# Recurrence, attention, cross-attention and product-key expert routing over 256 tokens

A Trainium2 kernel in raw Bass, and a series of changes to it. Each change is traced through the code, then its result is given.

Tensor multiplies the activations of 256 tokens by weight units held in the two slots of `wsp`, whose high part comes from scalar and whose low part comes from vector or gpsimd, and accumulates in `acc`. Attention and cross-attention scores pass through `bank` and `pbuf`, where vector scales the exponentials in `normalise`. Routing then runs per head: `key_scores` on tensor, `key_rows` on scalar, and `route_part` and, per batch of heads, `gates` on vector, after which gpsimd scatters the gates into `wmap`. The key loop puts GELU scores into `act_w`, which `weigh` multiplies by blocks read back from `wmap` before the product with `v`. Counted semaphores order the engines, and `link` makes vector wait for its own last result.

## The inputs

The reference program's inputs, by name, type and shape:

~~~text
x: float32 [1, 256, 1024]
mem: float32 [1, 256, 1024]
ln_mix_g: float32 [1, 1024]
w_in: float32 [1, 1024, 2560]
conv_w: float32 [1, 4, 512]
conv_b: float32 [1, 512]
lru_wa: float32 [1, 8, 64, 64]
lru_ba: float32 [1, 512]
lru_wx: float32 [1, 8, 64, 64]
lru_bx: float32 [1, 512]
lru_lambda: float32 [1, 512]
gn_lru_g: float32 [1, 512]
gn_attn_g: float32 [1, 512]
w_out: float32 [1, 1024, 1024]
ln_cross_g: float32 [1, 1024]
ln_mem_g: float32 [1, 1024]
w_cq: float32 [1, 1024, 1024]
w_ck: float32 [1, 1024, 1024]
w_cv: float32 [1, 1024, 1024]
w_co: float32 [1, 1024, 1024]
ln_ffn_g: float32 [1, 1024]
peer_wq: float32 [1, 1024, 2048]
peer_subkeys: float32 [1, 8, 2, 128, 128]
peer_u: float32 [1, 16384, 1024]
peer_v: float32 [1, 16384, 1024]
ln_final_g: float32 [1024]
~~~

## The kernel

This version passes the check below. Parts that the changes do not touch are left out, as marked.

~~~python
from contextlib import ExitStack
import concourse.bass as bass
from concourse import mybir
F32 = mybir.dt.float32
F32R = mybir.dt.float32r
U32 = mybir.dt.uint32
ALU = mybir.AluOpType
ACT = mybir.ActivationFunctionType
X = mybir.AxisListType.X
XY = mybir.AxisListType.XY
ds = bass.ds
P = 128
T, D = 256, 1024
TT, DC = T // P, D // P
LC = 4
HEADS, DH = 8, 64
CHEADS, CDH = 4, 256
PH, TOPK, KEYS = 8, 16, 128
CONV = 4
EPS = 1e-6
NEG = -1e30
LOWEST = -3.0e38
WCOL = 256
PAR = {}
# ... lines 25 to 29 left out
NPAR = _at
UNITS = ([("w_in", WCOL * i, "cols") for i in range(8)] + [("w_in", WCOL * i, "rows") for i in range(8, 10)]
# ... lines 32 to 36 left out
NU = len(UNITS)
WRAW = 4
POOL_LOW = (U_CQ, U_PQ)
ACT_SCALED = ((2, 1), (3, 0))
DVE_EVAC = set(range(U_OUT, U_CV3)) | set(range(U_CO, U_PQ))
GRP = 4
NS = 32
DT = T - NS
HT = P - 2 * NS
OT = 32
NGRP = OT // GRP
WT = P + HT
NSD = NS * PH * TOPK // P
FMA0, NVG = 34, 3
NZERO = 6
WBK = 2
NWB = KEYS // WBK
SETS = ((0, 0, 64, 8), (0, 64, 64, 8), (1, 0, 32, 4), (1, 32, 32, 4))
BATCHES = ((0, 0, 1), (0, 1, 3), (0, 3, 5), (0, 5, PH), (1, 0, PH))
EARLY = 2
PARTS0 = 14
HALVES = 0
WEAVE = 92
ROUTE0 = 95
def build(nc, x, mem, par, wa, wx, w, keys_t, u_t, v, wmap, adump, xres, out):
    ctx = ExitStack()
    with ctx:
        base = 16512
        def at(name, off, shape, dt=F32):
            return nc.alloc_sbuf_tensor_at(name, [P] + shape, dt, offset=base + off)
        def sem(name):
            return ctx.enter_context(nc.semaphore(name))
        K = 1024
        act_s = at("act_s", 0, [KEYS, NS])
        act_w = at("act_w", 16 * K, [KEYS, DT])
        vg = at("vg", 0, [NVG, D])
        acc_s = at("acc_s", 12 * K, [D])
# ... lines 74 to 144 left out
        def flat(ap):
            return ap.rearrange("p a b -> p (a b)")
        bank = [ctx.enter_context(nc.psum_tensor(f"bank{i}", [P, 512], F32)) for i in range(4, 8)]
        acc = ctx.enter_context(nc.psum_tensor("acc", [P, 4, 512], F32))
        SS, RS = 0, 16
        ND = 32
        SP = 48
        QS = 96
        WARM = 104
        GS = 72
# ... lines 155 to 189 left out
        def pcol(name, c, n=1):
            o = PAR[name][0] + c
            return pars[:, o:o + n]
        def rows(ap):
            return ap.rearrange("(t p) d -> p t d", p=P)
        wd = {n: a.rearrange("(c p) n -> p c n", p=P) for n, a in w.items()}
        vd = v.rearrange("(i q j) d -> q i j d", i=KEYS, j=2)
        SCB, TRB, OUB = 0, 2, 3
# ... lines 198 to 202 left out
        def wevac(eng, u):
            if u in (U_CV3 - 1, U_PQ - 1):
                eng.wait_ge(s_res, TT if u < U_CQ else 2 * TT)
            elif u in DVE_EVAC:
                eng.wait_ge(s_wevd, sum(1 for k in DVE_EVAC - {U_CV3 - 1} if k <= u))
            else:
                eng.wait_ge(s_weva, sum(1 for k in range(u + 1) if k not in DVE_EVAC))
        def norm_count(n, t):
            return TT * n + t + 1 + (n > 1)
        def part_key(n):
            return -(-3 * (n - PARTS0 + 1) // 2) - 1
        def set_ranks(ap, k):
            o = PH * sum(nr for _, _, _, nr in SETS[:k])
            return ap[:, o:o + PH * SETS[k][3]].rearrange("p (h r) -> p h r", h=PH)
        def batch_key(b):
            t, h0, h1 = BATCHES[b]
            return part_key(4 * (PH * t + h1) - 1)
        def eslot(k, part, second):
            return (hl[:, 0], hl[:, 1], hl2, hl3v if second else hl3u)[k][:, part]
        wz = wmap.rearrange("(p a n) o -> p a (n o)", p=P, n=512)
        wm = wmap.rearrange("(i j t) o -> i j (t o)", i=KEYS, t=WT)
        def ubank(j):
            return bank[j % 4] if j < WEAVE else bank[j % 2]
        def group_token(g):
            return HT + OT - GRP * (g + 1)
        def wslots(p):
            return (whl if p % 4 < 2 else whl2)[:, 2 * (p % 2):2 * (p % 2) + 2]
        def fma_step(c):
            return FMA0 + c * (KEYS - 4 - FMA0) // NSD
        ones_sq = iota
        def vbank(c):
            return acc[:, c] if c < 4 else bank[c - 4]
        def placed(j):
            return GRP * max(0, min(NGRP, (j - ROUTE0) // 2 + 1))
        block = ctx.enter_context(nc.Block())
        @block.sync
        def _(sp):
# ... lines 240 to 244 left out
            def unit(u):
                name, c0, _ = UNITS[u]
                if u >= WRAW:
                    wsplit(sp, u - WRAW)
                sp.dma_start(wraw[:, u % WRAW], wd[name][:, :, c0:c0 + WCOL]).then_inc(s_wr[u % WRAW], 16)
# ... lines 250 to 269 left out
            sp.wait_ge(s_res, 2 * TT)
            sp.dma_start(rows(xres), xr[:]).then_inc(s_xd, 16)
            ad = adump.rearrange("(i j t) o -> i j (t o)", i=KEYS, t=NS)
            def dump(j0, j1):
                sp.wait_ge(s_ua, j1)
                sp.dma_start(ad[:, j0:j1], act_s[:, j0:j1]).then_inc(s_ad, 16)
            for j in range(4, KEYS):
# ... lines 277 to 282 left out
            for k in range(4):
                sp.wait_ge(s_ul, KEYS - 4 + k + 1)
                sp.dma_start(raw[:, k // 2, k % 2], vd[k // 2][:, k % 2]).then_inc(s_raw[k], 16)
            sp.wait_ge(s_rt, TT * PH)
            for k, (_, _, _, nr) in enumerate(SETS):
                sp.wait_ge(s_sca[k], 16 * nr * PH)
            def weights(p):
                if p >= 2:
                    sp.wait_ge(s_A, p - 1)
                sp.dma_start(wblk[:, p % 2], wm[:, WBK * p:WBK * p + WBK]).then_inc(s_wb[p % 2], 16)
            for p in range(4):
                weights(p)
# ... lines 295 to 307 left out
        def _(pool):
            nc.gpsimd.memset(bd[:].rearrange("p a b c -> p (a b c)"), 0.0).then_inc(s_const, 1)
            nc.gpsimd.memset(zeros[:], 0.0).then_inc(s_const, 1)
            nc.gpsimd.memset(ident[:], 0.0).then_inc(s_pool, 1)
            nc.gpsimd.memset(mask[:], 0.0).then_inc(s_pool, 1)
            pool.wait_ge(s_pool, 2)
            nc.gpsimd.affine_select(out=ident[:], in_=ident[:], compare_op=ALU.not_equal, fill=1.0, base=0,
                                    pattern=[[-1, P]], channel_multiplier=1).then_inc(s_const, 1)
# ... lines 316 to 319 left out
            nc.gpsimd.iota(iota[:], pattern=[[1, P]], base=0, channel_multiplier=0,
                           allow_small_or_imprecise_dtypes=True).then_inc(s_const, 1)
            nc.gpsimd.memset(ones[:], 1.0).then_inc(s_const, 1)
            for t in range(TT):
                nc.gpsimd.iota(tcol[:, t:t + 1], pattern=[[1, 1]], base=P * t, channel_multiplier=1,
                               allow_small_or_imprecise_dtypes=True).then_inc(s_const, 1)
            nc.gpsimd.memset(tcol[:, 3:4], EPS).then_inc(s_const, 1)
            nc.gpsimd.memset(cx[:, :, 0:CONV - 1], 0.0).then_inc(s_const, 1)
            def add(dst, src):
                return nc.gpsimd.tensor_tensor(dst, dst, src, ALU.add)
            pool.wait_ge(s_gss, 1)
            add(r_[:, 0], r_[:, 1]).then_inc(s_gad, 1)
            add(r_[:, 2], r_[:, 3]).then_inc(s_gad, 1)
            pool.wait_ge(s_gad, 2)
            add(r_[:, 0], r_[:, 2]).then_inc(s_gad, 1)
            for c in range(1, LC):
                pool.wait_ge(s_gss, 1 + c + 1)
                pool.wait_ge(s_gad, 2 + c)
                add(i_[:, 0], i_[:, c]).then_inc(s_gad, 1)
            for u in POOL_LOW:
                pool.wait_ge(s_wh, u + 1)
                nc.gpsimd.tensor_tensor(wsp[:, u % 2, 1], wraw[:, u % WRAW], wsp[:, u % 2, 0].bitcast(F32),
                                        ALU.subtract).then_inc(s_wlp, 1)
            pool.wait_ge(s_zero, 16 * NZERO)
            for b, (t, h0, h1) in enumerate(BATCHES):
                pool.wait_ge(s_gr, b + 1)
                for h in range(h0, h1):
                    for k in (2 * t, 2 * t + 1):
                        nr = SETS[k][3]
                        if h:
                            pool.wait_ge(s_sca[k], 16 * nr * h)
                        for r in range(nr):
                            nc.gpsimd.indirect_dma_start(
                                out=wmap, out_offset=bass.IndirectOffsetOnAxis(ap=set_ranks(widx, k)[:, h, r:r + 1], axis=0),
                                in_=set_ranks(gate, k)[:, h, r:r + 1], in_offset=None, compute_op=ALU.add).then_inc(s_sca[k], 16)
            def weigh(b, q):
                aw = act_w[:, ds(b * WBK, WBK), 0:WT]
                nc.gpsimd.tensor_tensor(aw, aw, wblk[:, q], ALU.mult).then_inc(s_A, 1)
            for p in range(4):
                pool.wait_ge(s_ua, WBK * p + WBK)
                pool.wait_ge(s_wb[p % 2], 16 * (p // 2 + 1))
                weigh(p, p % 2)
            pool.wait_ge(s_gm, NGRP)
            nc.gpsimd.memset(ones_sq[:], 1.0).then_inc(s_one, 1)
            pool.wait_ge(s_ad, 16 * 5)
            for c in range(NSD):
                nc.gpsimd.indirect_dma_start(out=aw_s[:, c:c + 1], out_offset=None, in_=adump,
                                             in_offset=bass.IndirectOffsetOnAxis(ap=idx_a[:, c:c + 1], axis=0)).then_inc(s_ag, 16)
            for c in range(NSD):
                if c >= NVG:
                    pool.wait_ge(s_fma, c - NVG + 1)
                nc.gpsimd.indirect_dma_start(out=vg[:, c % NVG], out_offset=None, in_=v,
                                             in_offset=bass.IndirectOffsetOnAxis(ap=idx_v[:, c:c + 1], axis=0)).then_inc(s_vg[c % NVG], 16)
        @block.scalar
        def _(act):
            def w_high(u):
                act.wait_ge(s_wr[u % WRAW], 16 * (u // WRAW + 1))
                if u >= 2:
                    act.wait_ge(s_wmm, u - 1)
                nc.scalar.activation(wsp[:, u % 2, 0], wraw[:, u % WRAW], ACT.Copy).then_inc(s_wh, 1)
            def unit(u):
                if u + 2 < NU:
                    w_high(u + 2)
                if u not in DVE_EVAC:
                    take_out(u)
            def take_out(u):
                act.wait_ge(s_wmm, u + 1)
                dst = unit_dst(u)
                for k in range(2):
                    last = nc.scalar.activation(dst(k), acc[:, 2 * (u % 2) + k, 0:WCOL], ACT.Copy)
                last.then_inc(s_weva, 1)
            def warm_sqrt():
                nc.scalar.activation(stat[:, WARM + 1:WARM + 2], stat[:, WARM:WARM + 1], ACT.Sqrt)
            def tile_deviation(n, t):
                act.wait_ge(s_var, norm_count(n, t))
                nc.scalar.activation(stat[:, RS + 2 * n + t:RS + 2 * n + t + 1], stat[:, SS + 2 * n + t:SS + 2 * n + t + 1],
                                     ACT.Sqrt).then_inc(s_std, 1)
            def squares(n, t, src, junk):
                nc.scalar.activation(junk[:, t], src[:, t], ACT.Square,
                                     accum_out=stat[:, SS + 2 * n + t:SS + 2 * n + t + 1]).then_inc(s_sq, 1)
            def split0(c0, c1):
                return nc.scalar.activation(wsp[:, 0, 0, c0:c1], wraw[:, 0, c0:c1], ACT.Copy)
# ... lines 402 to 408 left out
                def cols(dst, u0):
                    return lambda k: dst[:, 2 * (u - u0) + k]
                def token_rows(dst, u0):
                    return lambda k: dst[:, k, WCOL * (u - u0):WCOL * (u - u0) + WCOL]
# ... lines 413 to 466 left out
            def group_high(c):
                src, gain = (a_, "gn_lru") if c < LC else (ya, "gn_attn")
                nc.scalar.activation(mixt[:, c, 0], src[:, c % LC], ACT.Copy, scale=pcol(gain, c % LC)).then_inc(s_gh, 1)
# ... lines 470 to 485 left out
            def head_group(c):
                act.wait_ge(s_pve, 2 * c + 2)
                group_high(LC + c)
                nc.scalar.activation(i_[:, c], ya[:, c], ACT.Square).then_inc(s_gss, 1)
# ... lines 490 to 509 left out
                def quarter(t, q):
                    c = QS + 4 * t + q
                    return nc.scalar.activation(xs[:, t, WCOL * q:WCOL * q + WCOL], xr[:, t, WCOL * q:WCOL * q + WCOL],
                                                ACT.Square, accum_out=stat[:, c:c + 1])
# ... lines 514 to 538 left out
            def cross_exp(h):
                n = HEADS + h
                softmax_exp(n, CDH ** -0.5, (T, T), bank[SCB + n % 2])
            def cross_out(h):
                act.wait_ge(s_pv, HEADS + h + 1)
                nc.scalar.activation(oct_[:, 2 * h:2 * h + 2, 0], bank[OUB][:].rearrange("p (c t) -> p c t", c=2),
                                     ACT.Copy).then_inc(s_gh, 1)
# ... lines 546 to 564 left out
            sr = srow[:].rearrange("p (t h) a k -> p t h (a k)", t=TT)
            def key_rows(h):
                act.wait_ge(s_ks, h + 1)
                nc.scalar.activation(sr[:, :, h], bank[h % 4][:].rearrange("p (t n) -> p t n", t=TT), ACT.Copy).then_inc(s_ke, 1)
            def gate_exp(b):
                t, h0, h1 = BATCHES[b]
                act.wait_ge(s_rt, PH * t + h1)
                ex = krow[:, t, 2, TOPK * h0:TOPK * h1]
                nc.scalar.activation(ex, ex, ACT.Exp).then_inc(s_ge, 1)
            def split_high(k, landed, free, ready, second=False):
                if landed is not None:
                    act.wait_ge(s_raw[k], landed)
                if free is not None:
                    act.wait_ge(*free)
                nc.scalar.activation(eslot(k, 0, second), raw[:, k // 2, k % 2], ACT.Copy).then_inc(ready, 1)
            def gelu(j):
                act.wait_ge(s_um, j + 1)
                n = placed(j)
                nc.scalar.activation(act_w[:, j, 0:DT - n], ubank(j)[:, 0:DT - n], ACT.Gelu)
                if n:
                    if j >= ROUTE0 + 2:
                        act.wait_ge(s_fx, j - ROUTE0 - 1)
                    nc.scalar.activation(late[:, j % 2, 0:n], ubank(j)[:, DT - n:DT], ACT.Gelu)
                nc.scalar.activation(act_s[:, j], ubank(j)[:, DT:T], ACT.Gelu).then_inc(s_ua, 1)
            def onehots_j(g):
                t0, slot = group_token(g) - HT, g % 2
                if g >= 2:
                    act.wait_ge(s_gm, g - 1)
                for k in range(GRP):
                    last = nc.scalar.activation(oh_j[:, slot, k], iota[:], ACT.Square, scale=-1.0,
                                                bias=kt3[:, 1, t0 + k:t0 + k + 1])
                last.then_inc(s_ojq, 1)
                act.wait_ge(s_ojq, g + 1)
                nc.scalar.activation(oh_j[:, slot], oh_j[:, slot], ACT.Relu, scale=-1.0, bias=ones[:, 0:1]).then_inc(s_oja, 1)
            for u in range(U_PQ, NU):
                take_out(u)
                if u + 2 < NU:
                    w_high(u + 2)
                if u < NU - 1:
                    key_rows(u - U_PQ)
                if u == U_PQ + 2:
                    gate_exp(0)
                if u == U_PQ + 5:
                    act.wait_ge(s_pv, HEADS + CHEADS)
                if u > U_PQ + 5:
                    split_high(u - U_PQ - 6, 16, None, s_uh)
            split_high(2, 16, (s_xd, 16), s_uh)
            key_rows(PH - 1)
            split_high(3, 16, None, s_uh)
            gate_exp(1)
            act.wait_ge(s_zero, 16 * NZERO)
            def a_high(p):
                act.wait_ge(s_A, p + 1)
                nc.scalar.activation(wslots(p)[:, :, 0], act_w[:, 2 * p:2 * p + 2], ACT.Copy).then_inc(s_Wh, 1)
            exps = EARLY
            for j in range(KEYS):
                gelu(j)
                landed = 16 * ((j + 4) // 4 + 1)
                if j < KEYS - 4:
                    split_high(j % 4, landed, (s_um, j + 1), s_uh)
                elif j < KEYS - 1:
                    split_high(j % 4, landed, (s_um, j + 1), s_vh, second=True)
                if exps < len(BATCHES) and j == batch_key(exps) + 2:
                    gate_exp(exps)
                    exps += 1
# ... lines 630 to 655 left out
            act.wait_ge(s_ss, 1)
            nc.scalar.activation(rst[:], acc[:, 0, 0:T], ACT.Sqrt, bias=tcol[:, 3:4], scale=1.0 / D).then_inc(s_fd, 1)
        @block.vector
        def _(dve):
            V = nc.vector
            chain = [0]
            def link(ins):
                chain[0] += 1
                ins.then_inc(s_dve, 1)
                dve.wait_ge(s_dve, chain[0])
            def w_low(u):
                dve.wait_ge(s_wh, u + 1)
                V.tensor_tensor(wsp[:, u % 2, 1], wraw[:, u % WRAW], wsp[:, u % 2, 0].bitcast(F32), ALU.subtract).then_inc(s_wl, 1)
            def unit(u):
                if u + 2 < NU:
                    w_low(u + 2)
            def tile_norm(n, t, src, dst):
                dve.wait_ge(s_sq, TT * n + t + 1 if n < 2 else 2 * TT + 5 * (n - 2) + 3 + t + 1)
                ss = stat[:, SS + 2 * n + t:SS + 2 * n + t + 1]
                if n >= 2:
                    link(V.tensor_reduce(ss, stat[:, QS + 4 * t:QS + 4 * t + 4], X, ALU.add))
                V.tensor_scalar(ss, ss, 1.0 / D, EPS, ALU.mult, ALU.add).then_inc(s_var, 1)
                dve.wait_ge(s_std, norm_count(n, t))
                rd = stat[:, RS + 2 * n + t:RS + 2 * n + t + 1]
                if (n, t) in ACT_SCALED:
                    V.reciprocal(rd, rd).then_inc(s_rcp, 1)
                else:
                    link(V.reciprocal(rd, rd))
                    V.tensor_scalar(dst[:, t], src[:, t], rd, None, ALU.mult).then_inc(s_xs, 1)
            def t_low(k, gain, dst):
                for c in range(DC):
# ... lines 687 to 696 left out
            def split0(c0, c1):
                return V.tensor_tensor(wsp[:, 0, 1, c0:c1], wraw[:, 0, c0:c1], wsp[:, 0, 0, c0:c1].bitcast(F32), ALU.subtract)
# ... lines 699 to 708 left out
            for s in range(1, CONV):
                dve.wait_ge(s_cv, LC * s)
                for mch in range(LC):
                    V.scalar_tensor_tensor(cv_[:, mch], cx[:, mch, s:s + T], pcol("conv_w", LC * s + mch), cv_[:, mch],
                                           ALU.mult, ALU.add).then_inc(s_cv, 1)
            t_low(1, "ln_mem", memt)
            unit(2)
# ... lines 716 to 727 left out
            link(V.scalar_tensor_tensor(sp8, q, 2.0, z, ALU.mult, ALU.add))
            V.tensor_scalar(sp8, sp8, -8.0, None, ALU.mult).then_inc(s_spc, 1)
            unit(4)
            unit(5)
# ... lines 732 to 736 left out
            link(V.tensor_tensor(r_[:], a_[:], a_[:], ALU.mult))
            V.scalar_tensor_tensor(th_[:], r_[:], 1.0, th_[:], ALU.add, ALU.mult).then_inc(s_b2, 1)
            unit(7)
            def normalise(n, widths):
                slot = n % 2
                st = ND + 6 * slot
                dve.wait_ge(s_ex, n + 1)
                link(V.reciprocal(stat[:, st + 4:st + 6], stat[:, st + 2:st + 4]))
                o = 0
                for t, wdt in enumerate(widths):
                    last = V.tensor_scalar(pbuf[:, slot, o:o + wdt], pbuf[:, slot, o:o + wdt], stat[:, st + 4 + t:st + 5 + t],
                                           None, ALU.mult)
                    o += wdt
                last.then_inc(s_pn, 1)
            def masked_max(h):
                slot = h % 2
                dve.wait_ge(s_sc, h + 1)
                if h >= 2:
                    dve.wait_ge(s_pt, h - 1)
                link(V.scalar_tensor_tensor(pbuf[:, slot, 0:3 * P], bank[SCB + slot][:, 0:3 * P], DH ** -0.5, mask[:],
                                            ALU.mult, ALU.add))
                V.tensor_reduce(stat[:, ND + 6 * slot:ND + 6 * slot + 1], pbuf[:, slot, 0:P], X, ALU.max, negate=True)
                V.tensor_reduce(stat[:, ND + 6 * slot + 1:ND + 6 * slot + 2], pbuf[:, slot, P:3 * P], X, ALU.max,
                                negate=True).then_inc(s_mx, 1)
            def head_out(h):
                half = slice(64 * (h % 2), 64 * (h % 2) + 64)
                dve.wait_ge(s_pv, h + 1)
                V.tensor_copy(ya[half, h // 2], bank[OUB][half, 0:T]).then_inc(s_pve, 1)
            masked_max(0)
            dve.wait_ge(s_sqr, 1)
            link(V.tensor_tensor(i_[:], i_[:], th_[:], ALU.mult))
            normalise(0, (P, 2 * P))
            masked_max(1)
            unit(8)
            for mch in range(LC):
                last = V.tensor_tensor_scan(r_[:, mch], a_[:, mch], i_[:, mch], 0.0, ALU.mult, ALU.add)
            link(last)
            dve.wait_ge(s_at, 2)
            V.tensor_tensor(a_[:], r_[:], gel[:], ALU.mult).then_inc(s_y, 1)
            def group_low(c):
                src, gain = (a_, "gn_lru") if c < LC else (ya, "gn_attn")
                dve.wait_ge(s_gh, c + 1)
                V.scalar_tensor_tensor(mixt[:, c, 1], src[:, c % LC], pcol(gain, c % LC), mixt[:, c, 0].bitcast(F32),
                                       ALU.mult, ALU.subtract).then_inc(s_gl, 1)
            for h in range(HEADS):
                if h:
                    if h + 1 < HEADS:
                        masked_max(h + 1)
                    normalise(h, (P, 2 * P))
                if h < HEADS - 1:
                    unit(9 + h)
                else:
                    group_low(LC)
                if h:
                    head_out(h - 1)
                if 3 <= h < 7:
                    group_low(h - 3)
            for c in range(LC + 1, DC - 1):
                group_low(c)
            head_out(HEADS - 1)
            group_low(DC - 1)
            unit(U_OUT - 1)
            dve.wait_ge(s_gmm, 1)
            V.tensor_scalar(stat[:, SS + 12:SS + 16], bank[OUB][:, T:T + 4], 1.0 / 512, EPS, ALU.mult, ALU.add).then_inc(s_var, 1)
            dve.wait_ge(s_std, 5)
            rs = stat[:, RS + 12:RS + 16]
# ... lines 803 to 812 left out
            def cross_residual(u, t):
                c0 = WCOL * (u - U_CO)
                xc = xr[:, t, c0:c0 + WCOL]
                return V.tensor_tensor(xc, acc[:, 2 * (u % 2) + t, 0:WCOL], xc, ALU.add)
# ... lines 817 to 832 left out
            def cross_max(h):
# ... lines 834 to 837 left out
                dve.wait_ge(s_pt, n - 1)
                V.tensor_scalar(stat[:, st:st + 2], stat[:, st:st + 2], -CDH ** -0.5, None, ALU.mult).then_inc(s_mx, 1)
                normalise(n, (T, T))
            def cross_low(h):
                dve.wait_ge(s_gh, DC + h + 1)
                V.tensor_tensor(oct_[:, 2 * h:2 * h + 2, 1], bank[OUB][:].rearrange("p (c t) -> p c t", c=2),
                                oct_[:, 2 * h:2 * h + 2, 0].bitcast(F32), ALU.subtract).then_inc(s_cl, 1)
# ... lines 845 to 859 left out
            def split_low(k, ready, have, second=False):
                dve.wait_ge(*have)
                V.tensor_tensor(eslot(k, 1, second), raw[:, k // 2, k % 2], eslot(k, 0, second).bitcast(F32),
                                ALU.subtract).then_inc(ready, 1)
# ... lines 864 to 870 left out
            def best16(src, work, k):
# ... lines 872 to 875 left out
                link(V.max_index(topi[:, k, 8:16], topv[:, k, 8:16], work))
            def route_part(n, part):
                t, h = n // PH, n % PH
                if part < 2:
# ... lines 880 to 887 left out
                else:
                    V.tensor_scalar(posu[:, 0], topi[:, 2], 4, None, ALU.logical_shift_right)
                    link(V.tensor_scalar(posu[:, 1], topi[:, 2], 15, None, ALU.bitwise_and))
                    link(V.tensor_tensor(eq[:].rearrange("p a k b -> p (a k) b"),
                                         flat(posu[:]).unsqueeze(2).broadcast_to([P, 2 * TOPK, TOPK]),
                                         iota[:, 0:TOPK].unsqueeze(1).broadcast_to([P, 2 * TOPK, TOPK]), ALU.is_equal))
                    link(V.tensor_tensor(eq[:], eq[:], topi[:, 0:2].unsqueeze(2).broadcast_to([P, 2, TOPK, TOPK]), ALU.mult))
                    ks = slice(TOPK * h, TOPK * h + TOPK)
                    link(V.tensor_reduce(krow[:, t, 0:2, ks], eq[:], X, ALU.add))
                    V.tensor_scalar(krow[:, t, 2, ks], topv[:, 2], topv[:, 2, 0:1], None, ALU.subtract).then_inc(s_rt, 1)
            def sparse_rows(dst, src):
                nr = NSD // PH
                to, fr = (a.rearrange("p (h k) -> p h k", h=PH) for a in (dst[:], src[:]))
                for r in range(TOPK // nr):
                    last = V.tensor_copy(to[NS * r:NS * r + NS], fr[P - NS:P, :, nr * r:nr * r + nr])
                link(last)
            def gates(b):
                t, h0, h1 = BATCHES[b]
                n, ks = h1 - h0, slice(TOPK * h0, TOPK * h1)
                link(V.scalar_tensor_tensor(dest[:, ks], krow[:, t, 0, ks], float(KEYS), krow[:, t, 1, ks], ALU.mult, ALU.add))
                if t == 1:
                    sparse_rows(idx_v, dest)
                link(V.tensor_scalar(dest[:, ks], dest[:, ks], float(WT), tcol[:, t:t + 1], ALU.mult, ALU.add))
                dve.wait_ge(s_ge, b + 1)
                ex = krow[:, t, 2, ks].rearrange("p (h k) -> p h k", k=TOPK)
                to = dest[:, ks].rearrange("p (h k) -> p h k", k=TOPK)
                gs = stat[:, GS:GS + n]
                link(V.tensor_reduce(gs, ex, X, ALU.add))
                link(V.reciprocal(gs, gs))
                link(V.tensor_tensor(ex, ex, gs.unsqueeze(2).broadcast_to([P, n, TOPK]), ALU.mult))
                if t == 1:
                    sparse_rows(gate_s, krow[:, t, 2])
                    link(V.tensor_scalar(idx_a[:], idx_v[:], float(NS), tcol[:, 2:3], ALU.mult, ALU.add))
                for k in (2 * t, 2 * t + 1):
                    _, t0, nt, nr = SETS[k]
                    for r in range(TOPK // nr):
                        p, src, rs = slice(nt * r, nt * r + nt), slice(t0, t0 + nt), slice(nr * r, nr * r + nr)
                        V.tensor_copy(set_ranks(gate, k)[p, h0:h1], ex[src, :, rs])
                        last = V.tensor_copy(set_ranks(widx, k)[p, h0:h1], to[src, :, rs])
                last.then_inc(s_gr, 1)
            def onehots_i(g):
                t0, slot = group_token(g) - HT, g % 2
                if g >= 2:
                    dve.wait_ge(s_gm, g - 1)
                for k in range(GRP):
                    c = t0 + k
                    last = V.tensor_scalar(oh_i[:, slot, k], iota[:], kt3[:, 0, c:c + 1], kt3[:, 2, c:c + 1],
                                           ALU.is_equal, ALU.mult)
                last.then_inc(s_oi, 1)
            def place(g):
                dve.wait_ge(s_gm, g + 1)
                j0, c = ROUTE0 + 2 * g, P + group_token(g)
                dve.wait_ge(s_ua, j0)
                w = bank[2 + g % 2][:].rearrange("p (t j) -> p j t", t=GRP)
                aw = act_w[:, :, c:c + GRP]
                V.tensor_copy(aw[:, j0:KEYS], w[:, j0:KEYS])
                V.tensor_tensor(aw[:, 0:j0], w[:, 0:j0], aw[:, 0:j0], ALU.mult).then_inc(s_gw, 1)
            def late_gelu(j):
                n = placed(j)
                dve.wait_ge(s_gw, n // GRP)
                dve.wait_ge(s_ua, j + 1)
                V.tensor_tensor(act_w[:, j, DT - n:DT], act_w[:, j, DT - n:DT], late[:, j % 2, 0:n], ALU.mult).then_inc(s_fx, 1)
            def route_parts(p0, p1):
                for p in range(p0, p1):
                    route_part(p // 4, p % 4)
            for r in range(P // NS):
                q = slice(NS * r, NS * r + NS)
                last = V.tensor_scalar(tcol[q, 2:3], tcol[q, 0:1], float(-NS * r), None, ALU.add)
            link(last)
            V.tensor_scalar(sel[:], iota[:, 0:NS], tcol[:, 2:3], None, ALU.is_equal)
            for u in range(U_PQ, NU - 2):
                unit(u)
                if u == U_PQ + 3:
                    gates(0)
                    route_parts(6, 7)
                else:
                    p0 = 2 * (u - U_PQ) - (u > U_PQ + 3)
                    route_parts(p0, p0 + 2)
            route_parts(11, 12)
            split_low(0, s_ul, (s_uh, 1))
            route_parts(12, PARTS0)
            for k in (1, 2, 3):
                split_low(k, s_ul, (s_uh, k + 1))
            gates(1)
            dve.wait_ge(s_zero, 16 * NZERO)
            def a_low(p):
                dve.wait_ge(s_Wh, p + 1)
                V.tensor_tensor(wslots(p)[:, :, 1], act_w[:, 2 * p:2 * p + 2], wslots(p)[:, :, 0].bitcast(F32), ALU.subtract).then_inc(s_Wl, 1)
            def weigh(p):
                dve.wait_ge(s_wb[p % 2], 16 * (p // 2 + 1))
                aw = act_w[:, 2 * p:2 * p + 2, 0:WT]
                V.tensor_tensor(aw, aw, wblk[:, p % 2], ALU.mult).then_inc(s_A, 1)
            def sparse_fma(c):
                if c == 0:
                    dve.wait_ge(s_ag, 16 * NSD)
                    V.tensor_tensor(w_s[:], gate_s[:], aw_s[:], ALU.mult).then_inc(s_ws, 1)
# ... lines 984 to 986 left out
                if c:
                    dve.wait_ge(s_fma, c)
                    V.scalar_tensor_tensor(acc_s[:], vg[:, c % NVG], w, acc_s[:], ALU.mult, ALU.add).then_inc(s_fma, 1)
                else:
                    V.tensor_scalar(acc_s[:], vg[:, 0], w, None, ALU.mult).then_inc(s_fma, 1)
            parts, batches = PARTS0, EARLY
            for j in range(KEYS):
# ... lines 994 to 997 left out
                elif j < KEYS - 1:
                    split_low(j % 4, s_vl, (s_vh, j + 5 - KEYS), second=True)
                if batches < len(BATCHES) and j == batch_key(batches) + 4:
                    gates(batches)
                    batches += 1
                if parts < 4 * TT * PH and j == part_key(parts):
                    route_part(parts // 4, parts % 4)
                    parts += 1
                if j in range(ROUTE0, ROUTE0 + 2 * NGRP, 2):
                    place((j - ROUTE0) // 2)
                if placed(j):
                    late_gelu(j)
                if j == ROUTE0 - 2:
                    dve.wait_ge(s_kte, 1)
                if j + 2 in range(ROUTE0, ROUTE0 + 2 * NGRP, 2):
                    onehots_i((j + 2 - ROUTE0) // 2)
                if j == KEYS - 2:
                    for p in range(2):
                        a_low(p)
            split_low(3, s_vl, (s_vh, 4), second=True)
            for p in (2, 3):
                a_low(p)
            c = 0
            for j in range(KEYS - 4):
                if j % 2 and (j + 7) // 2 < NWB:
                    weigh((j + 7) // 2)
                split_low(j % 4, s_vl, (s_vh, j + 5), second=True)
                if j % 2 == 0 and 4 <= (j + 6) // 2 < NWB:
                    a_low((j + 6) // 2)
                if c < NSD and j == fma_step(c):
                    sparse_fma(c)
                    c += 1
            for c in range(DC):
                dve.wait_ge(s_ysp, c + 1)
                dve.wait_ge(s_yc, c + 1)
                V.tensor_tensor(fin[:, c, NS:T], vbank(c)[:, 0:DT], fin[:, c, NS:T], ALU.add).then_inc(s_ya, 1)
            dve.wait_ge(s_fd, 1)
            link(V.reciprocal(rst[:], rst[:]))
# ... lines 1036 to 1038 left out
        def _(pe):
            def transposes(n, src, busy=0, u=0):
                for t in range(TT):
                    if t and busy:
                        wevac(pe, u - 2)
                        keep_busy(busy, acc[:, 2 * (u % 2)], ident[:])
                    pe.wait_ge(s_xs, TT * n + t + 1)
                    for c in range(DC):
                        o = T * (c % 2) + P * t
                        last = pe.transpose(bank[c // 2][:, o:o + P], src[:, t, P * c:P * c + P], ident[:])
                        if t == 1 and c % 2:
                            last.then_inc(s_tr, 1)
            def unit(u, xin, fresh=None, part=(0, DC)):
                if u == 0:
                    pe.wait_ge(s_w0l, 1)
                elif part[0] == 0:
                    wsplit(pe, u)
                    if u >= 2:
                        wevac(pe, u - 2)
                kind = UNITS[u][2]
                wh, wl = wsp[:, u % 2, 0], wsp[:, u % 2, 1]
                for k in range(2):
                    q = slice(P * k, P * k + P)
                    groups = ((0, LC), (LC, DC)) if kind == "groups" else ((0, DC),)
                    for g, (c0, c1) in enumerate(groups):
                        dst = acc[:, 2 * (u % 2) + k, WCOL * g:WCOL * g + WCOL]
                        for c in range(max(c0, part[0]), min(c1, part[1])):
                            if u == 0 and k == 0 and c == 4:
                                pe.wait_ge(s_wl, 1)
                            if fresh and k == 0:
                                pe.wait_ge(fresh[0], fresh[1] + c + 1)
                            if kind == "cols":
                                ops = ((wh[:, c, q], xin[:, c, 0]), (wh[:, c, q], xin[:, c, 1]), (wl[:, c, q], xin[:, c, 0]))
                            else:
                                ops = ((xin[:, c, 0, q], wh[:, c]), (xin[:, c, 0, q], wl[:, c]), (xin[:, c, 1, q], wh[:, c]))
                            for n, (a, b) in enumerate(ops):
                                last = pe.matmul(dst, a, b, start=(c == c0 and n == 0), stop=(c == c1 - 1 and n == 2))
                    if k == 0 and u in (U_CV3 - 1, U_PQ - 1):
                        last.then_inc(s_t0, 1)
                if part[1] == DC:
                    last.then_inc(s_wmm, 1)
# ... lines 1080 to 1086 left out
            def probs_t(h):
# ... lines 1088 to 1092 left out
                pe.transpose(bank[TRB][:, P:2 * P], p[:, P:2 * P], ident[:])
                pe.transpose(bank[TRB][:, 2 * P:3 * P], p[:, 2 * P:3 * P], ident[:]).then_inc(s_pt, 1)
            def head_pv(h):
                half = slice(64 * (h % 2), 64 * (h % 2) + 64)
# ... lines 1097 to 1101 left out
                pe.matmul(bank[OUB][half, P:T], v_sb[:, 1, vh], ptr[:, h % 2, T:T + P], start=False, stop=True).then_inc(s_pv, 1)
            def keep_busy(n, dst, src):
                for _ in range(n):
                    pe.matmul(dst[:, 0:P], src, src, start=True, stop=True, skip_group_check=True)
# ... lines 1106 to 1194 left out
            cross_probs_t(2)
            pe.wait_ge(s_cl, 2)
            unit(U_CO, oct_, part=(0, 2))
            cross_pv(2)
            cross_probs_t(3)
            unit(U_CO, oct_, part=(2, 4))
            cross_pv(3)
            unit(U_CO, oct_, part=(4, 6))
            pe.wait_ge(s_cl, 4)
            unit(U_CO, oct_, part=(6, 8))
            for u in range(U_CO + 1, U_PQ):
                unit(u, oct_)
            transposes(3, xs, 5, U_PQ)
            keep_busy(3, acc[:, 0], ident[:])
            unit(U_PQ, xt, (s_tl, 3 * DC))
            pe.wait_ge(s_keys, 16)
            def key_scores(h):
                wevac(pe, U_PQ + h)
                if h >= 4:
                    pe.wait_ge(s_ke, h - 3)
                for t in range(TT):
                    for a in range(2):
                        c = T * t + KEYS * a
                        last = pe.matmul(bank[h % 4][:, c:c + KEYS], qpt[:, 2 * h + a, P * t:P * t + P], keys[:, 2 * h + a],
                                         start=True, stop=True)
                last.then_inc(s_ks, 1)
            for u in range(U_PQ + 1, NU):
                unit(u, xt, part=(0, LC))
                key_scores(u - U_PQ - 1)
                unit(u, xt, part=(LC, DC))
            def u_key(slot, dst):
                uh = eslot(slot, 0, False).rearrange("p (c i) -> p c i", c=DC)
                ul = eslot(slot, 1, False).rearrange("p (c i) -> p c i", c=DC)
                for c in range(DC):
                    pe.matmul(dst, uh[:, c], xt[:, c, 0], start=(c == 0), stop=False)
                    pe.matmul(dst, uh[:, c], xt[:, c, 1], start=False, stop=False)
                    last = pe.matmul(dst, ul[:, c], xt[:, c, 0], start=False, stop=(c == DC - 1))
                last.then_inc(s_um, 1)
            for k in range(4):
                pe.wait_ge(s_ul, k + 1)
                pe.wait_ge(s_ke, 5 + k)
                u_key(k, ubank(k)[:, 0:T])
                if k == 0:
                    key_scores(PH - 1)
            with pe.Fori(1, WEAVE // 4) as it:
                for k in range(4):
                    pe.wait_ge(s_ul, it * 4 + (k + 1))
                    pe.wait_ge(s_ua, it * 4 + (k - 3))
                    u_key(k, bank[k][:, 0:T])
            def route(g):
                slot = g % 2
                pe.wait_ge(s_oi, g + 1)
                pe.wait_ge(s_oja, g + 1)
                if g >= 2:
                    pe.wait_ge(s_gw, g - 1)
                for k in range(GRP):
                    last = pe.matmul(bank[2 + slot][:, P * k:P * k + P], oh_i[:, slot, k], oh_j[:, slot, k], start=True, stop=True)
                last.then_inc(s_gm, 1)
            for j in range(WEAVE, KEYS):
                pe.wait_ge(s_ul, j + 1)
                pe.wait_ge(s_ua, j - 3 if j < WEAVE + 2 else j - 1)
                u_key(j % 4, ubank(j)[:, 0:T])
                if j == WEAVE:
                    pe.wait_ge(s_gr, len(BATCHES))
                    pe.wait_ge(s_ua, WEAVE)
                    for k in range(3):
                        last = pe.transpose(bank[2][:, P * k:P * k + P], krow[:, 1, k], ident[:])
# ... lines 1262 to 1264 left out
            def v_key(k, first=False, final=False):
                vh, vl = eslot(k % 4, 0, True), eslot(k % 4, 1, True)
                whole = (whl if k % 8 < 4 else whl2)[:, k % 4]
                for c in range(DC):
                    if first and c == 4:
                        pe.wait_ge(s_ua, KEYS)
                        pe.wait_ge(s_gw, NGRP)
                    q = slice(P * c, P * c + P)
# ... lines 1273 to 1285 left out
            def square_sum(c):
                pe.wait_ge(s_fs, c + 1)
                return pe.matmul(acc[:, 0, 0:T], ones_sq[:], ysq[:, c], start=c == 0, stop=c == DC - 1, skip_group_check=True)
# ... lines 1289 to 1328 left out
def kernel(**inputs):
# ... lines 1330 to 1332 left out
    def chunks(a, n):
        return np.asarray(a).reshape(-1, n, P).transpose(2, 0, 1).reshape(P, -1)
# ... lines 1335 to 1348 left out
    ap = {k: nc.dram_tensor(k, a.shape, mybir.dt.from_np(a.dtype), kind="ExternalInput").ap() for k, a in arrays.items()}
    wmap = nc.dram_tensor("wmap", (KEYS * KEYS * WT, 1), F32, kind="Internal").ap()
    adump = nc.dram_tensor("adump", (KEYS * KEYS * NS, 1), F32, kind="Internal").ap()
    xres = nc.dram_tensor("xres", (T, D), F32, kind="Internal").ap()
    out = nc.dram_tensor("out", (D, T), F32, kind="ExternalOutput").ap()
# ... lines 1354 to 1358 left out
~~~

## The check

Each version is built for the chip and then run in the instruction-level simulator with its race detector on. The run must end, and the outputs must be finite and agree with the reference within bounds. A version can fail by a data race (a PSUM bank conflict among them), a semaphore race, a deadlock, NaN or inf, wrong values, a read of memory that it has not written, or a refusal by the build. The simulator fills memory that was never written with NaN and refuses most reads of bytes that still belong to an earlier tile.

## Change 1, to the kernel above

This one passes the check and is taken as given; some later changes start from it.

~~~diff
--- before.py
+++ after.py
@@ -52,7 +52,7 @@
 WBK = 2
 NWB = KEYS // WBK
 SETS = ((0, 0, 64, 8), (0, 64, 64, 8), (1, 0, 32, 4), (1, 32, 32, 4))
-BATCHES = ((0, 0, 1), (0, 1, 3), (0, 3, 5), (0, 5, PH), (1, 0, PH))
+BATCHES = ((0, 0, 1), (0, 1, 3), (0, 3, 5), (0, 5, PH), (1, 0, 3), (1, 3, PH))
 EARLY = 2
 PARTS0 = 14
 HALVES = 0
@@ -352,13 +352,6 @@
                             nc.gpsimd.indirect_dma_start(
                                 out=wmap, out_offset=bass.IndirectOffsetOnAxis(ap=set_ranks(widx, k)[:, h, r:r + 1], axis=0),
                                 in_=set_ranks(gate, k)[:, h, r:r + 1], in_offset=None, compute_op=ALU.add).then_inc(s_sca[k], 16)
-            def weigh(b, q):
-                aw = act_w[:, ds(b * WBK, WBK), 0:WT]
-                nc.gpsimd.tensor_tensor(aw, aw, wblk[:, q], ALU.mult).then_inc(s_A, 1)
-            for p in range(4):
-                pool.wait_ge(s_ua, WBK * p + WBK)
-                pool.wait_ge(s_wb[p % 2], 16 * (p // 2 + 1))
-                weigh(p, p % 2)
             pool.wait_ge(s_gm, NGRP)
             nc.gpsimd.memset(ones_sq[:], 1.0).then_inc(s_one, 1)
             pool.wait_ge(s_ad, 16 * 5)
@@ -602,7 +595,7 @@
                     w_high(u + 2)
                 if u < NU - 1:
                     key_rows(u - U_PQ)
-                if u == U_PQ + 2:
+                if u == U_PQ + 1:
                     gate_exp(0)
                 if u == U_PQ + 5:
                     act.wait_ge(s_pv, HEADS + CHEADS)
@@ -772,6 +765,7 @@
                 last = V.tensor_tensor_scan(r_[:, mch], a_[:, mch], i_[:, mch], 0.0, ALU.mult, ALU.add)
             link(last)
             dve.wait_ge(s_at, 2)
+            normalise(1, (P, 2 * P))
             V.tensor_tensor(a_[:], r_[:], gel[:], ALU.mult).then_inc(s_y, 1)
             def group_low(c):
                 src, gain = (a_, "gn_lru") if c < LC else (ya, "gn_attn")
@@ -782,7 +776,8 @@
                 if h:
                     if h + 1 < HEADS:
                         masked_max(h + 1)
-                    normalise(h, (P, 2 * P))
+                    if h > 1:
+                        normalise(h, (P, 2 * P))
                 if h < HEADS - 1:
                     unit(9 + h)
                 else:
@@ -904,8 +899,10 @@
             def gates(b):
                 t, h0, h1 = BATCHES[b]
                 n, ks = h1 - h0, slice(TOPK * h0, TOPK * h1)
-                link(V.scalar_tensor_tensor(dest[:, ks], krow[:, t, 0, ks], float(KEYS), krow[:, t, 1, ks], ALU.mult, ALU.add))
-                if t == 1:
+                last_batch = b == len(BATCHES) - 1
+                kd = slice(0, TOPK * PH) if last_batch else ks
+                link(V.scalar_tensor_tensor(dest[:, kd], krow[:, t, 0, kd], float(KEYS), krow[:, t, 1, kd], ALU.mult, ALU.add))
+                if last_batch:
                     sparse_rows(idx_v, dest)
                 link(V.tensor_scalar(dest[:, ks], dest[:, ks], float(WT), tcol[:, t:t + 1], ALU.mult, ALU.add))
                 dve.wait_ge(s_ge, b + 1)
@@ -915,7 +912,7 @@
                 link(V.tensor_reduce(gs, ex, X, ALU.add))
                 link(V.reciprocal(gs, gs))
                 link(V.tensor_tensor(ex, ex, gs.unsqueeze(2).broadcast_to([P, n, TOPK]), ALU.mult))
-                if t == 1:
+                if last_batch:
                     sparse_rows(gate_s, krow[:, t, 2])
                     link(V.tensor_scalar(idx_a[:], idx_v[:], float(NS), tcol[:, 2:3], ALU.mult, ALU.add))
                 for k in (2 * t, 2 * t + 1):
@@ -957,11 +954,11 @@
             V.tensor_scalar(sel[:], iota[:, 0:NS], tcol[:, 2:3], None, ALU.is_equal)
             for u in range(U_PQ, NU - 2):
                 unit(u)
-                if u == U_PQ + 3:
+                if u == U_PQ + 2:
                     gates(0)
-                    route_parts(6, 7)
+                    route_parts(4, 5)
                 else:
-                    p0 = 2 * (u - U_PQ) - (u > U_PQ + 3)
+                    p0 = 2 * (u - U_PQ) - (u > U_PQ + 2)
                     route_parts(p0, p0 + 2)
             route_parts(11, 12)
             split_low(0, s_ul, (s_uh, 1))
@@ -1013,8 +1010,12 @@
                     onehots_i((j + 2 - ROUTE0) // 2)
                 if j == KEYS - 2:
                     for p in range(2):
+                        weigh(p)
+                    for p in range(2):
                         a_low(p)
             split_low(3, s_vl, (s_vh, 4), second=True)
+            for p in (2, 3):
+                weigh(p)
             for p in (2, 3):
                 a_low(p)
             c = 0
~~~

## Change 2, on top of change 1

~~~diff
--- before.py
+++ after.py
@@ -595,7 +595,7 @@
                     w_high(u + 2)
                 if u < NU - 1:
                     key_rows(u - U_PQ)
-                if u == U_PQ + 1:
+                if u == U_PQ + 2:
                     gate_exp(0)
                 if u == U_PQ + 5:
                     act.wait_ge(s_pv, HEADS + CHEADS)
@@ -776,8 +776,7 @@
                 if h:
                     if h + 1 < HEADS:
                         masked_max(h + 1)
-                    if h > 1:
-                        normalise(h, (P, 2 * P))
+                    normalise(h, (P, 2 * P))
                 if h < HEADS - 1:
                     unit(9 + h)
                 else:
~~~

The change moves `gate_exp(0)` one unit later and removes the `h > 1` condition around `normalise` in the vector loop over heads. Two things are to be checked: whether each head's `pbuf` slot is scaled exactly once, with `s_pn` counting one per head, and whether scalar reaches `gate_exp(0)` without needing work that vector issues after `gates(0)` waits on `s_ge`.

`normalise(1, (P, 2 * P))` already stands before the loop over heads, and the loop now calls `normalise(h, (P, 2 * P))` for h = 1 as well. Each call scales `pbuf[:, 1]` in place and adds one to `s_pn`. After the first call the slot is ready for tensor, whose `probs_t` transposes head 1 and then raises `s_pt` to 2. Between the two calls vector passes `unit(9)`, which waits for `s_wh`, and `masked_max(2)`, which waits for `s_sc` at 3 and `s_pt` at 1, head 0's transposes. The second call waits for `s_ex` at 2, already met, and for its own reciprocal. The guard of `s_pt` at 2 belongs to `masked_max(3)`, at h = 2. The second scaling therefore overwrites slot 1 with no wait on `s_pt` for head 1's transposes: a data race.

Head 1 would also be scaled twice and `s_pn` would reach 9 for eight heads, but that count goes wrong only when the racing write completes.

`gate_exp(0)` needs route part 3 and the low weights of unit U_PQ + 3, both issued by vector at U_PQ + 1, before `gates(0)`; that place holds.

Verdict: it fails with a data race.

Result: the version failed with a data race.

~~~text
RaceCondition: Single-core race (core 0)
WRITE(pbuf_105) without proper synchronization with prior op READ(pbuf_105) which is PE instruction #592, but this WRITE is only synchronized with PE instructions through #543.
Prior Instruction I-6756 :  PE Matmult wait:S[s_att_probs_t]>=1 out=[dt.float32@bank6_set:[[512, 128], [1, 128]]] in=[dt.float32@ident_63_set:[[128, 128], [1, 128]], dt.float32@pbuf_105_set+512:[[1024, 128], [1, 128]]] start_tensor_calc=True stop_tensor_calc=True is_transpose=True tile_size=(128, 128) tile_position=(0, 0) 
[cut]
~~~

## Change 3, to the kernel above

~~~diff
--- before.py
+++ after.py
@@ -608,9 +608,9 @@
                     act.wait_ge(s_pv, HEADS + CHEADS)
                 if u > U_PQ + 5:
                     split_high(u - U_PQ - 6, 16, None, s_uh)
-            split_high(2, 16, (s_xd, 16), s_uh)
             key_rows(PH - 1)
-            split_high(3, 16, None, s_uh)
+            for k in (2, 3):
+                split_high(k, 16, (s_xd, 16) if k == 2 else None, s_uh)
             gate_exp(1)
             act.wait_ge(s_zero, 16 * NZERO)
             def a_high(p):
~~~

The change moves `key_rows(PH - 1)` ahead of `split_high(2)` on scalar and folds the splits of keys 2 and 3 into one loop. Two things are to be checked: whether tensor reaches `key_scores(PH - 1)` and its `s_ks` increment without needing `split_high(2)`, and whether the writes to `eslot` 2 and 3 still follow the `s_xd` wait, with `s_uh` counting keys in order.

Tensor issues `key_scores(PH - 1)` right after `u_key(0, ...)`, which waits for `s_ul` at 1 and `s_ke` at 5. `s_ul` at 1 comes from `split_low(0, s_ul, (s_uh, 1))`, and `s_uh` at 1 from `split_high(0)` at u = U_PQ + 6. `s_ke` at 5 is `key_rows(4)`, inside the same scalar loop. `key_scores(7)` itself needs `take_out(U_PQ + 7)`, the loop's last unit, and `s_ke` at 4. Seven increments of `s_ks` come from tensor's unit loop and this is the eighth, the value `key_rows(7)` waits for. Nothing on that path needs the split of key 2. `key_rows(7)` no longer follows the `s_xd` wait, but `key_rows(0)` to `key_rows(6)` write `srow` ahead of it too.

After `key_rows(PH - 1)` the loop runs k = 2 with `(s_xd, 16)` and k = 3 with `None`. The `s_xd` wait stands in scalar's stream before both activations, and the Trainium skill's page on PSUM states that ScalarE's queue is strict FIFO, so key 3 also follows it. Keys 0 and 1 raised `s_uh` to 1 and 2 in the loop; keys 2 and 3 make it 3 and 4, matching vector's `(s_uh, k + 1)`.

Verdict: it passes the check.

Result: the version passed the check.

## Change 4, to the kernel above

~~~diff
--- before.py
+++ after.py
@@ -1204,8 +1204,7 @@
             unit(U_CO, oct_, part=(6, 8))
             for u in range(U_CO + 1, U_PQ):
                 unit(u, oct_)
-            transposes(3, xs, 5, U_PQ)
-            keep_busy(3, acc[:, 0], ident[:])
+            transposes(3, xs)
             unit(U_PQ, xt, (s_tl, 3 * DC))
             pe.wait_ge(s_keys, 16)
             def key_scores(h):
~~~

The change drops the `keep_busy` matmuls in and after `transposes(3, ...)`, and with them the `wevac(pe, U_PQ - 2)` inside that call. Two things are to be checked: whether `unit(U_PQ, ...)` still waits for unit `U_PQ - 2` to leave its `acc` slots before writing them, and whether earlier waits alone order the transposes into `bank` after that bank's last readers.

`unit(U_PQ, xt, (s_tl, 3 * DC))` is called with the default part (0, DC), so its branch `elif part[0] == 0:` runs `wsplit(pe, u)` and, as u is at least 2, `wevac(pe, u - 2)`. The matmuls write `acc[:, 2 * (u % 2) + k, ...]`, the slots that unit U_PQ - 2 of equal parity used. The wait for that unit therefore stands in `unit` itself, before its first write. The dropped `keep_busy` matmuls incremented no semaphore, and the first matmul of each group has `start` true, so nothing accumulates onto what they left.

The dropped wait stood under `if t and busy:`, so it ran only between t = 0 and t = 1. The transposes of t = 0 cover c = 0 to 7, hence `bank[0]` to `bank[3]`, and were already issued ahead of it, behind `s_xs` at 7 and the earlier `pe.wait_ge(s_cl, 4)`, which follows `cross_low(3)`'s read of `bank[OUB]`. The transposes of t = 1 go to the same four banks, later in tensor's stream, behind `s_xs` at 8. Every wait that covers the first tile covers the second.

Verdict: it passes the check.

Result: the version passed the check.

## Change 5, on top of change 1

~~~diff
--- before.py
+++ after.py
@@ -352,6 +352,13 @@
                             nc.gpsimd.indirect_dma_start(
                                 out=wmap, out_offset=bass.IndirectOffsetOnAxis(ap=set_ranks(widx, k)[:, h, r:r + 1], axis=0),
                                 in_=set_ranks(gate, k)[:, h, r:r + 1], in_offset=None, compute_op=ALU.add).then_inc(s_sca[k], 16)
+            def weigh(b, q):
+                aw = act_w[:, ds(b * WBK, WBK), 0:WT]
+                nc.gpsimd.tensor_tensor(aw, aw, wblk[:, q], ALU.mult).then_inc(s_A, 1)
+            for p in range(4):
+                pool.wait_ge(s_ua, WBK * p + WBK)
+                pool.wait_ge(s_wb[p % 2], 16 * (p // 2 + 1))
+                weigh(p, p % 2)
             pool.wait_ge(s_gm, NGRP)
             nc.gpsimd.memset(ones_sq[:], 1.0).then_inc(s_one, 1)
             pool.wait_ge(s_ad, 16 * 5)
@@ -590,12 +597,10 @@
                 act.wait_ge(s_ojq, g + 1)
                 nc.scalar.activation(oh_j[:, slot], oh_j[:, slot], ACT.Relu, scale=-1.0, bias=ones[:, 0:1]).then_inc(s_oja, 1)
             for u in range(U_PQ, NU):
-                take_out(u)
-                if u + 2 < NU:
-                    w_high(u + 2)
-                if u < NU - 1:
-                    key_rows(u - U_PQ)
-                if u == U_PQ + 1:
+                unit(u)
+                if u > U_PQ:
+                    key_rows(u - U_PQ - 1)
+                if u == U_PQ + 4:
                     gate_exp(0)
                 if u == U_PQ + 5:
                     act.wait_ge(s_pv, HEADS + CHEADS)
@@ -954,17 +959,17 @@
             V.tensor_scalar(sel[:], iota[:, 0:NS], tcol[:, 2:3], None, ALU.is_equal)
             for u in range(U_PQ, NU - 2):
                 unit(u)
-                if u == U_PQ + 2:
+                if u == U_PQ + 4:
                     gates(0)
-                    route_parts(4, 5)
-                else:
-                    p0 = 2 * (u - U_PQ) - (u > U_PQ + 2)
+                    route_parts(6, 7)
+                elif u > U_PQ:
+                    p0 = 2 * (u - U_PQ - 1) if u < U_PQ + 5 else 7
                     route_parts(p0, p0 + 2)
-            route_parts(11, 12)
             split_low(0, s_ul, (s_uh, 1))
-            route_parts(12, PARTS0)
+            route_parts(9, 12)
             for k in (1, 2, 3):
                 split_low(k, s_ul, (s_uh, k + 1))
+            route_parts(12, PARTS0)
             gates(1)
             dve.wait_ge(s_zero, 16 * NZERO)
             def a_low(p):
@@ -1010,12 +1015,8 @@
                     onehots_i((j + 2 - ROUTE0) // 2)
                 if j == KEYS - 2:
                     for p in range(2):
-                        weigh(p)
-                    for p in range(2):
                         a_low(p)
             split_low(3, s_vl, (s_vh, 4), second=True)
-            for p in (2, 3):
-                weigh(p)
             for p in (2, 3):
                 a_low(p)
             c = 0
@@ -1220,9 +1221,11 @@
                                          start=True, stop=True)
                 last.then_inc(s_ks, 1)
             for u in range(U_PQ + 1, NU):
-                unit(u, xt, part=(0, LC))
-                key_scores(u - U_PQ - 1)
-                unit(u, xt, part=(LC, DC))
+                unit(u, xt)
+                if u < NU - 1:
+                    key_scores(u - U_PQ - 1)
+            key_scores(PH - 2)
+            key_scores(PH - 1)
             def u_key(slot, dst):
                 uh = eslot(slot, 0, False).rearrange("p (c i) -> p c i", c=DC)
                 ul = eslot(slot, 1, False).rearrange("p (c i) -> p c i", c=DC)
@@ -1235,8 +1238,6 @@
                 pe.wait_ge(s_ul, k + 1)
                 pe.wait_ge(s_ke, 5 + k)
                 u_key(k, ubank(k)[:, 0:T])
-                if k == 0:
-                    key_scores(PH - 1)
             with pe.Fori(1, WEAVE // 4) as it:
                 for k in range(4):
                     pe.wait_ge(s_ul, it * 4 + (k + 1))
~~~

The change returns `weigh` for blocks 0 to 3 to gpsimd, issues `key_scores` after whole units, and shifts `key_rows`, `gate_exp(0)`, `gates(0)` and the route parts later. Two things are to be checked: whether the waits among `key_scores`, `key_rows`, `gate_exp(0)` and `gates(0)` form no cycle and keep head order, and whether `s_A` counts each block's `weigh` once before `a_high` reads it.

Tensor issues `key_scores` for heads 0 to 5 after units U_PQ + 1 to U_PQ + 6, and heads 6 and 7 after unit NU - 1. Scalar's `key_rows` takes heads 0 to 6 at u = U_PQ + 1 to U_PQ + 7 and head 7 after the loop, so both sides keep head order. `key_scores(h)` needs `take_out(U_PQ + h)` and, from h = 4, `key_rows(h - 4)`; scalar issues both before `key_rows(h)`. `gate_exp(0)` follows `key_rows(3)`, which needs the low weights of unit U_PQ + 4 from vector's `unit(U_PQ + 2)`; its `s_rt` at 1 comes from part 3, issued in that same pass. Vector waits on `s_ge` two units later, and no circle forms.

On gpsimd `weigh` runs for p = 0 to 3, each behind `s_ua` at 2p + 2 and its `s_wb`, and raises `s_A` to 4. Vector's own calls start at p = 4 in the last loop, after `a_low(3)`, which through `a_high(3)` needs `s_A` at 4. Each block is counted once, before its `a_high`.

Verdict: it passes the check.

Result: the version passed the check.
